# A change to a kernel

A Trainium2 kernel in raw Bass. Each change is traced through the code before it is run; then its result is given, and at the end why.

## The inputs

From the reference program:

~~~python
D_MODEL = 1024
BATCH = 1
SEQ = 256
DEPTH = 1
NORM_EPS = 1e-6
GDN_HEADS = 4
GDN_HEAD_DIM = 128
GDN_WIDTH = GDN_HEADS * GDN_HEAD_DIM
GDN_CONV = 4
GDN_CHUNK = 64
NSA_HEADS = 8
NSA_KV_GROUPS = 2
NSA_GROUP_HEADS = NSA_HEADS // NSA_KV_GROUPS
NSA_HEAD_DIM = 64
NSA_WIDTH = NSA_HEADS * NSA_HEAD_DIM
NSA_KV_WIDTH = NSA_KV_GROUPS * NSA_HEAD_DIM
CMP_BLOCK = 32
CMP_STRIDE = 16
CMP_HIDDEN = 128
SEL_BLOCK = 64
SEL_COUNT = 16
WINDOW = 512
Q_BLOCK = 128
ROPE_THETA = 500000.0
ROPE_DIM = NSA_HEAD_DIM // 4
FORCED_SCORE = 1000.0
NEG_INF = -1e30
FFN_HIDDEN = -(-8 * D_MODEL // (3 * 256)) * 256
IN_SIZES = (3 * GDN_WIDTH, GDN_WIDTH, GDN_HEADS, GDN_HEADS,
            NSA_WIDTH, NSA_KV_WIDTH, NSA_KV_WIDTH, NSA_KV_WIDTH, NSA_KV_WIDTH, NSA_KV_WIDTH, NSA_KV_WIDTH,
            3 * NSA_HEADS, D_MODEL, D_MODEL)
IN_WIDTH = 4 * GDN_WIDTH + 2 * GDN_HEADS + NSA_WIDTH + 6 * NSA_KV_WIDTH + 3 * NSA_HEADS + 2 * D_MODEL
D_MIX = D_MODEL
HEAD_DIM = 64
TOP_K = 2
def setup_inputs(seed=0):
    out = dict(first_inputs(seed))
    for name, value in second_inputs(seed + 1).items():
        if name != "x":
            out[name + "_2"] = value
    return out
def setup_inputs(seed=0):
    import zlib
    import numpy as np
    out = dict(_drawn_inputs(seed))
    spreads = {}
    factors = {'cmp_pos_k': 8.0,
     'cmp_pos_v': 5.399,
     'f_b_in_2': 2.828,
     'f_freq_2': 3.152,
     'norm2_g_2': 3.166,
     'b_group_2': 5.32,
     'b_router_2': 6.145,
     'final_g_2': 2.954}
    for name, (base, spread) in spreads.items():
        noise = np.random.default_rng([zlib.crc32(name.encode()), seed]).standard_normal(out[name].shape)
        drawn = base * np.exp(spread * noise) if base else spread * noise
        out[name] = jnp.asarray(drawn.astype(out[name].dtype))
    for name, factor in factors.items():
        out[name] = (out[name] * factor).astype(out[name].dtype)
    return out
~~~

## The kernel

This version passes the check below. Parts that the changes do not touch are left out, as marked.

~~~python
from contextlib import ExitStack
import concourse.bass as bass
from concourse import mybir
F32 = mybir.dt.float32
I32 = mybir.dt.int32
ALU = mybir.AluOpType
ACT = mybir.ActivationFunctionType
AX_X = mybir.AxisListType.X
P = 128
T = 256
NB = T // P
D = 1024
KT = D // P
# ... lines 14 to 30 left out
NHT = DH2 // P
# ... lines 32 to 39 left out
BANK = 512
# ... lines 41 to 53 left out
C_FB = C_FBIAS + NHT
# ... lines 55 to 70 left out
SHARED = {
# ... lines 72 to 90 left out
    "mix_tensor": [("four_projected", 2), ("scale_wide", 1), ("four1_made", 4), ("four2_made", 1), ("fo_summed", 1), ("z_turned", 2),
# ... lines 92 to 94 left out
    "mix_vector": [("scale_spread", 1), ("z_ready", 1), ("fo_mean", 1), ("fo_normed", 1), ("prod_ready", 1), ("y_hy_ready", 1), ("hy_mean", 2),
# ... lines 96 to 100 left out
PLACE = {stage: (name, sum(n for _, n in stages[:i])) for name, stages in SHARED.items() for i, (stage, _) in enumerate(stages)}
def since(stage, n):
    return PLACE.get(stage, (stage, 0))[1] + n
# ... lines 104 to 116 left out
def two_layer_program(nc, dram, dump=None):
    with ExitStack() as ctx:
        sig = Signals(nc, ctx)
# ... lines 120 to 189 left out
        turned = lambda q, part: sum(b + 1 for b, _, _ in JOBS[:q]) + part
# ... lines 191 to 200 left out
        K_LO, K_HI = slice(0, KT // 2), slice(KT // 2, KT)
# ... lines 202 to 223 left out
        h_block = lambda k, b: hT[:, (K_LO, K_HI)[k], TOK[b]]
        def in_block(c, k, h):
            return ring[:, c % 4, :].rearrange("p (k n) -> p k n", n=BANK)[:, (K_LO, K_HI)[k], h * 256:(h + 1) * 256]
# ... lines 227 to 262 left out
        zT = m_unit[1].rearrange("p (c t) -> p c t", t=T)
# ... lines 264 to 274 left out
        y_fo = silu_z.rearrange("p b n -> p (b n)").rearrange("p (c t) -> p c t", t=T)
# ... lines 276 to 329 left out
        def item_steps(pe):
# ... lines 331 to 338 left out
            def turn(bank, part):
                for c in range(2):
                    m = pe.transpose(ps[:, bank, c * P:(c + 1) * P], part[:, c * P:(c + 1) * P], ident)
# ... lines 342 to 344 left out
            def gate_up(w, tiles=range(KT)):
                for k in tiles:
# ... lines 347 to 409 left out
        stream = [("w_in", n) for n in range(11)] + [("cmp", 0), ("branch", 0), ("branch", 1), ("w_out", 0), ("w_out", 1)]
        where = {what: (n % 4, n // 4 + 1) for n, what in enumerate(stream)}
        def arrived(eng, what):
            slot, use = where[what]
            eng.wait_ge(sig(f"slot{slot}_loaded"), 16 * use)
            return ring[:, slot, :]
        def wait_used(eng, what):
            kind, i = what
            name, n = {"w_in": ("qkv_projected", 2) if i < 1 else ("block_made", 7 * i) if i < 6 else ("projected", 2 * (i - 6) + 2), "cmp": ("hid_made", 1),
                       "branch": ("branch_made", 2 * i + 2), "w_out": ("w_out_made", i + 3)}[kind]
            eng.wait_ge(sig(name), since(name, n))
        @block.sync
        def _(sp):
            sp.dma_start(x[:, 0, :], dram["x"][:, 0, :]).then_inc(sig("x0_loaded"), 16)
            sp.dma_start(squares[:, IDENT, :], dram["squares"][:, IDENT, :]).then_inc(sig("ident_loaded"), 16)
            sp.dma_start(cols, dram["cols"]).then_inc(sig("cols_loaded"), 16)
            sp.dma_start(x[:, 1, :], dram["x"][:, 1, :]).then_inc(sig("x1_loaded"), 16)
            for n, what in enumerate(stream):
                slot, use = where[what]
                if n >= 4:
                    wait_used(sp, stream[n - 4])
                dst = ring[:, slot, :]
                kind, i = what
                if kind == "w_in" and i == 6:
# ... lines 434 to 440 stand in the diff
                elif kind == "cmp":
                    src = dram["cmp_w1"].rearrange("p v a n -> p (v a n)")
                elif kind == "branch":
                    src = dram["w_branch"][i].rearrange("p k n -> p (k n)")
                else:
                    src = dram["w_out"][i].rearrange("p k n -> p (k n)")
                sp.dma_start(dst, src).then_inc(sig(f"slot{slot}_loaded"), 16)
                if n == 2:
                    sp.dma_start(squares[:, 1:, :], dram["squares"][:, 1:, :]).then_inc(sig("squares_loaded"), 16)
                if n == 1:
                    sp.dma_start(rows, dram["rows"]).then_inc(sig("rows_loaded"), 16)
                    sp.dma_start(rope, dram["rope"]).then_inc(sig("nsa_const_loaded"), 16)
                    sp.dma_start(vis, dram["vis"]).then_inc(sig("nsa_const_loaded"), 16)
                    sp.dma_start(cmp_w2, dram["cmp_w2"]).then_inc(sig("nsa_const_loaded"), 16)
                    sp.dma_start(filt_in, dram["filt_in"]).then_inc(sig("filter_small_loaded"), 16)
                    sp.dma_start(filt_mid, dram["filt_mid"].rearrange("p a n -> p (a n)")).then_inc(sig("filter_small_loaded"), 16)
                    sp.dma_start(w_route_wide, dram["w_route"]).then_inc(sig("mix_const_loaded"), 16)
            sp.wait_ge(sig("o_made"), N_CHUNK)
            for name, dst in (("dft_fwd", own[:, 0, :]), ("dft_par", own[:, 1, 0:2 * T]), ("decay", own[:, 4, :])):
                sp.dma_start(dst, dram[name].rearrange("p a n -> p (a n)")).then_inc(sig("filter_loaded"), 16)
            sp.dma_start(filt_out, dram["filt_out"]).then_inc(sig("filter_loaded"), 16)
            wait_used(sp, ("branch", 0))
            def load_gate_up(n):
                sp.dma_start(ring[:, n % 3, :], dram["w_gu"][n].rearrange("p k h n -> p (k h n)")).then_inc(sig(f"gu{n % 3}_loaded"), 16)
            def load_down(n):
                sp.dma_start(dn_home[n], dram["w_dn"][n].rearrange("p f n -> p (f n)")).then_inc(sig(f"dn{n // 2}_loaded"), 16)
            def load_in2(c):
                slot = IN2_SLOTS[c]
                sp.dma_start(ring[:, slot, :], dram["w_in2"][c].rearrange("p k n -> p (k n)")).then_inc(sig(f"slot{slot}_loaded"), 16)
            load_gate_up(0)
            sp.wait_ge(sig("ob_turned"), NB)
            sp.dma_start(emb, dram["emb"]).then_inc(sig("filter_small_loaded"), 16)
            wait_used(sp, ("branch", 1))
            for name, dst in (("dft_inv", own[:, 2, :]), ("dft_time", own[:, 3, :])):
                sp.dma_start(dst, dram[name].rearrange("p a n -> p (a n)")).then_inc(sig("mix_const_loaded"), 16)
# ... lines 476 to 506 left out
            for half, slot in enumerate(OUT2_SLOTS):
                sp.wait_ge(sig("last_product"), since("last_product", 7))
                sp.dma_start(ring[:, slot, :], dram["w_out2"][half].rearrange("p k n -> p (k n)")).then_inc(sig(f"slot{slot}_loaded"), 16)
            def load_part(par, expert, n, slot, signal=None):
                src = dram["w_exp"][expert].rearrange("p i n -> p (i n)")[:, n * 4096:(n + 1) * 4096] if isinstance(expert, int) \
                    else dram["w_exp"][bass.ds(expert, 1)].rearrange("e p i n -> p (e i n)")[:, n * 4096:(n + 1) * 4096]
                sp.dma_start(ring[:, slot, :], src).then_inc(sig(signal or f"item{par}_{n}_loaded"), 16)
# ... lines 514 to 520 left out
            def load_spare(n, first, end, to):
                src = dram["w_exp"][SPARE_ITEM].rearrange("p i n -> p (i n)")[:, n * 4096 + first * DE:n * 4096 + end * DE]
                sp.dma_start(to, src).then_inc(sig("spare_loaded"), 16)
            sp.wait_ge(sig("u2_projected"), 6)
            for n, slot in enumerate(FIRST_SLOTS):
# ... lines 526 to 531 left out
            gate = dram["w_exp"][EXTRA_ITEM].rearrange("p i n -> p (i n)")
# ... lines 533 to 537 left out
            down = dram["w_exp"][SPARE_ITEM].rearrange("p i n -> p (i n)")[:, 8192:12288]
# ... lines 539 to 557 left out
            last = dram["w_exp"][LAST].rearrange("p i n -> p (i n)")
# ... lines 559 to 574 left out
            for i in range(1, 3):
                at = slice((i + 1) * 1024, (i + 2) * 1024)
                sp.dma_start(ring[:, ITEM_SLOTS[1][1], at], last[:, 4096:8192][:, at]).then_inc(sig(f"last_up{i}_loaded"), 16)
            sp.wait_ge(sig("item_down_made"), N_EXP - 2)
            for i in range(2):
                sp.dma_start(ring[:, ITEM_SLOTS[1][2], i * 2048:(i + 1) * 2048], last[:, 8192 + i * 2048:8192 + (i + 1) * 2048])\
                  .then_inc(sig(f"last_down{i}_loaded"), 16)
# ... lines 582 to 584 left out
            with sp.If(n_over > 0):
                with sp.Fori(0, n_over) as i:
                    sp.wait_ge(sig("over_next"), i + 1)
                    expert = sp.value_load(table_i[0:1, bass.ds(i, 1)], min_val=0, max_val=N_EXP - 1)
                    for n, slot in enumerate(ITEM_SLOTS[0]):
                        sp.dma_start(ring[:, slot, :], dram["w_exp"][bass.ds(expert, 1)].rearrange("e p i n -> p (e i n)")[:, n * 4096:(n + 1) * 4096])\
                          .then_inc(sig("over_loaded"), 16)
            for half in range(2):
                for b, signal in ((1, "out_vector"), (0, "out_scalar")):
                    at = slice(half * BANK, (half + 1) * BANK)
                    sp.wait_ge(sig(signal), half + 1)
                    sp.dma_start(dram["out"][:, b, at], x[:, b, at]).then_inc(sig("out_stored"), 16)
            sp.wait_ge(sig("out_stored"), 16 * 2 * NB)
        @block.gpsimd
        def _(pool):
# ... lines 600 to 602 left out
            for t in (inv, invT):
                for r in DIAGONAL:
                    pool.tensor_copy(t[r].rearrange("p b h n -> p (b h) n"), spread(ident[r, r], 1, NB * H_GDN)).then_inc(sig("inverse_started"), 1)
# ... lines 606 to 609 left out
        def _(pe):
            def transposes(bank, sources, signal):
                for n, s in enumerate(sources):
                    m = pe.transpose(ps[:, bank, n * P:(n + 1) * P], s, ident)
                m.then_inc(sig(signal), 1)
# ... lines 615 to 619 left out
            def project_block(c, b):
                w = arrived(pe, ("w_in", c)).rearrange("p (k n) -> p k n", n=BANK)
                width = 288 if c == 6 else BANK
                n = 2 * (c - 6) + b
                if n >= 4:
                    pe.wait_ge(sig("projected_out"), n - 3)
# ... lines 626 to 629 left out
            def project(c):
                for b in range(NB):
                    project_block(c, b)
            def last_gate(b, bank, first, end):
                w = arrived(pe, ("w_in", 10)).rearrange("p (k n) -> p k n", n=BANK)
                for k in range(first, end):
                    m = pe.matmul(ps[:, bank, :], hT[:, k, b * P:(b + 1) * P], w[:, k, :], start=(k == 0), stop=(k == KT - 1))
                if end == KT:
                    m.then_inc(sig("projected"), 1)
            def keep_busy(widths):
                for width in widths:
                    pe.matmul(ps[:, 7, 0:width], zeros[:, 0:P], zeros[:, 0:width], start=True, stop=True)
            pe.wait_ge(sig("warm_ready"), since("warm_ready", 1))
            keep_busy((BANK, BANK, BANK))
            pe.wait_ge(sig("ident_loaded"), 16)
            for b in range(NB):
                if b:
                    keep_busy((BANK,))
                pe.wait_ge(sig(f"x{b}_loaded"), 16)
                for half in range(2):
# ... lines 650 to 669 stand in the diff
                    out = in_bank(c, bank)
                    for k in range(KT // 2):
                        lhs = left[:, k, i * P:(i + 1) * P] if c < 3 else left[:, k, :]
                        m = pe.matmul(out[:, i * P:(i + 1) * P] if c < 3 else out, lhs, right[:, k, :],
                                      start=start and i == 0 and k == 0, stop=(k == KT // 2 - 1), skip_group_check=True)
                m.then_inc(sig("block_made"), 1)
            def project_blocks(c):
                summed, copied = 4 * (c - 1), 3 * (c - 1)
                arrived(pe, ("w_in", c))
                if c < 3:
                    a, b = (lambda row, k: in_block(c, k, row)), h_block
                    left, right = in_sums[c], h_right
                else:
                    a, b = (lambda row, k: h_block(k, row)), (lambda k, col: in_block(c, k, col))
                    left, right = h_left, in_sums[c]
                if c == 1:
                    pe.wait_ge(sig("h_scaled"), since("h_scaled", 1))
                elif c == 2:
                    pe.wait_ge(sig("qkv_out"), 2)
                else:
# ... lines 690 to 721 left out
                    pe.matmul(pair(6)[:, b, h, :], beta_lhs[:, b, h, :], ident, start=True, stop=True)
            pe.wait_ge(sig("projected_out"), 2)
            gt = g_tok.rearrange("p b h -> p (b h)")
            pe.matmul(ps[:, 2, 0:8], sq(CUM), gt, start=True, stop=True)
            pe.matmul(ps[:, 2, 8:16], sq(SAME), gt, start=True, stop=True).then_inc(sig("gc_ready"), 1)
            project_block(7, 1)
            pe.wait_ge(sig("gc_read"), since("gc_read", 1))
            project(8)
            pe.wait_ge(sig("kb_ready"), since("kb_ready", 1))
            pe.wait_ge(sig("gc_out"), since("gc_out", 1))
            for b in range(NB):
                for h in range(H_GDN):
                    pe.matmul(pair(4)[:, b, h, :], kT[:, b, h, :], kbT[:, b, h, :], start=True, stop=True)
                    m = pe.matmul(pair(6)[:, b, h, :], kT[:, b, h, :], qT[:, b, h, :], start=True, stop=True)
            m.then_inc(sig("kk_ready"), 1)
            project_block(9, 0)
            for n, (src, done) in enumerate(((kT, "a_ready"), (vT, "qk_ready"))):
                pe.wait_ge(sig(done), since(done, 1))
                for b in range(NB):
                    for h in range(H_GDN):
# ... lines 742 to 750 stand in the diff
                    for s in range(2):
                        for g in range(NSA_G):
                            for b in range(NB):
                                for l2 in range(2):
                                    at = (2 * s + g) * P + b * CHUNK
                                    m = pe.matmul(ps[l2 * NSA_D:(l2 + 1) * NSA_D, 7, at:at + CHUNK], nsa[:, b, 8 + 2 * s + g, :],
                                                  ident[:, l2::2], start=True, stop=True)
                    m.then_inc(sig("pairs_made"), 1)
                    for b in range(NB):
                        transposes(4 + b, [nsa[:, b, 2 * r:2 * r + 2, :].rearrange("p h d -> p (h d)") for r in range(NSA_R)], "nq_turned")
                    transposes(6, [nsa[:, b, h:h + 2, :].rearrange("p h d -> p (h d)") for h in (12, 16) for b in range(NB)], "nk_turned")
                elif t == 1:
                    w1 = arrived(pe, ("cmp", 0)).rearrange("p (s a n) -> p s a n", s=2, a=CMP_A)
                    pe.wait_ge(sig("pairs_ready"), since("pairs_ready", 1))
                    pe.wait_ge(sig("nq_ready"), since("nq_ready", 2))
                    for i in range(CMP_A // 2):
                        for j in range(4):
                            s, a = j // 2, 2 * i + j % 2
                            m = pe.matmul(ps[32 * j:32 * (j + 1), 4, 0:P], pairs_all[:, s, a, :], w1[:, s, a, :],
                                          start=(i == 0), stop=(i == CMP_A // 2 - 1))
# ... lines 771 to 817 left out
                    for g in range(NSA_G):
                        gp = slice(g * NSA_D, (g + 1) * NSA_D)
                        m = pe.matmul(ps[:, 4 + g, rr * nk:(rr + 1) * nk], nqT[gp, 2 * half + rr, b * P:(b + 1) * P],
                                      nkT[gp, kind, 0:nk], start=True, stop=True)
                m.then_inc(sig("scores_made"), 1)
            def job_turn(q):
                b = JOBS[q][0]
                pe.wait_ge(sig("probs_ready"), q + 1)
                if q:
                    pe.wait_ge(sig("o_job_out"), q)
                else:
                    pe.wait_ge(sig("projected_out"), 9)
                for part in range(b + 1):
                    transposes(6 + part, [probs[q % 2][:, n * P:(n + 1) * P] for n in range(4 * part, 4 * part + 4)], "probs_turned")
            def job_output(q):
                b, kind, half = JOBS[q]
                for h in range(4):
                    if h in (0, 2):
                        pe.wait_ge(sig("probsT_ready"), turned(q, 1 + (h // 2) * b))
                    for kb in range(b + 1):
                        m = pe.matmul(ps[:, 6 + h // 2, (h % 2) * NSA_D:(h % 2 + 1) * NSA_D], probsT[:, h * (b + 1) + kb, :],
# ... lines 839 to 844 stand in the diff
                    last_gate(0, 6, *GATE_STEPS[n])
                for b in range(NB):
                    pe.wait_ge(sig("off_ready"), NB * n + b + 1)
                    if n:
                        pe.wait_ge(sig("inverse_ready"), NB * (n - 1) + b + 1)
                    for h in range(H_GDN):
# ... lines 851 to 857 stand in the diff
                        for r in DIAGONAL:
                            if n < N_LEVEL - 1:
                                pe.matmul(diag(2, b)[r, h, :], invT[r, b, h, :], mid[r, b, h, :], start=True, stop=True)
                            m = pe.matmul(diag(0, b)[r, h, :], mid[r, b, h, :], invT[r, b, h, :], start=True, stop=True)
                    m.then_inc(sig("step_made"), 1)
                attention_step(2 * n + 1)
            for b in range(NB):
                pe.wait_ge(sig("inverse_ready"), NB * (N_LEVEL - 1) + b + 1)
                for h in range(H_GDN):
                    for r in DIAGONAL:
                        m = pe.matmul(pair(0)[r, b, h, :], invT[r, b, h, :], vb[r, b, h, :], start=True, stop=True)
                m.then_inc(sig("uw_made"), 1)
            for b in range(NB):
                for h in range(H_GDN):
                    for n, r in enumerate(DIAGONAL):
                        m = pe.matmul(by_half(n)[:, b, h, :], kbg[r, b, h, :], invT[r, b, h, :], start=True, stop=True)
            m.then_inc(sig("uw_made"), 1)
            attention_step(2 * N_LEVEL)
            heads = range(H_GDN)
            for c in range(N_CHUNK):
                b, r = c // 2, slice(CHUNK * (c % 2), CHUNK * (c % 2) + CHUNK)
                if c:
                    attention_step(2 * N_LEVEL + 2 * c)
# ... lines 881 to 900 left out
                attention_step(2 * N_LEVEL + 2 * c + 1)
            pe.wait_ge(sig("o_copied"), since("o_copied", 1))
            for t, steps in zip(range(2 * N_LEVEL + 2 * N_CHUNK, OUTPUTS_TURNED), ((0, 1), (1, 5), (5, 6), (6, KT))):
                attention_step(t)
# ... lines 905 to 917 left out
            attention_step(OUTPUTS_TURNED)
# ... lines 919 to 921 left out
            attention_step(OUTPUTS_TURNED + 1)
# ... lines 923 to 926 left out
            pe.wait_ge(sig("projected_out"), 11)
# ... lines 928 to 974 left out
            for ct in range(NHT):
                m = pe.matmul(ps[:, 3, ct:ct + 1], kern_abs[:, 0, 0, ct * P:(ct + 1) * P], cols[:, C_ONE:C_ONE + 1], start=True, stop=True)
# ... lines 977 to 999 left out
            def gate_up(n):
                w, s, done = gu_weights(n), gu_sums(n), 3 * (n - 1)
                main, p2, p5, p3 = (made_half(n, j) for j in range(4))
                pe.wait_ge(sig(f"gu{n % 3}_loaded"), 16 * (n // 3 + 1))
# ... lines 1004 to 1007 left out
                product(main, w[:, K_LO, 0, :], hT[:, K_LO, TOK[0]], True)
# ... lines 1009 to 1021 left out
            def down(n, order):
# ... lines 1023 to 1025 left out
                pe.wait_ge(sig(f"dn{n // 2}_loaded"), 32 if n < N_FC - 1 else 16)
# ... lines 1027 to 1038 left out
            for n in range(N_FC - 1):
                down(n, (2, 3, 4, 5, 1, 6, 7))
            down(N_FC - 1, (1, 6, 7, 5, 2, 3, 4))
            def mix_weights(slot):
                pe.wait_ge(sig(f"slot{slot}_loaded"), 16 * (len(stream) // 4 + 1 if slot < 4 else 1))
            pe.wait_ge(sig("filter_loaded"), 64)
            pe.wait_ge(sig("low_banks_read"), since("low_banks_read", 1))
            pe.wait_ge(sig("kern_split"), since("kern_split", 1))
            for b in range(NB):
                for i in range(2):
                    m = pe.matmul(ps[:, 2 * b + i, :], dft_par[:, b, i * P:(i + 1) * P], kern[:, i, b, :], start=True, stop=True)
            m.then_inc(sig("kernF_made"), 1)
            for b in range(NB):
                pe.wait_ge(sig("x3_step"), b + 1)
                for half in range(2):
                    transposes(4 + 2 * b + half, [x[:, b, (4 * half + n) * P:(4 * half + n + 1) * P] for n in range(4)], "x3_turned")
            def project_fourier():
                mix_weights(IN2_SLOTS[3])
                w = ring[:, IN2_SLOTS[3], :].rearrange("p (k n) -> p k n", n=BANK)
                for b in range(NB):
                    pe.wait_ge(sig("h3_ready"), since("h3_ready", 2 * b + 2))
# ... lines 1060 to 1065 stand in the diff
                mix_weights(slot)
                w = ring[:, slot, :].rearrange("p (k n) -> p k n", n=BANK)
                if n in (2, 3):
                    pe.wait_ge(sig("four_ready"), since("four_ready", n - 1))
# ... lines 1070 to 1075 stand in the diff
                                      start=(k == 0), stop=(k == KT - 1))
                m.then_inc(sig("u2_projected"), 1)
            def project_mixed(banks, tiles, src, first, last):
                for b, half in banks:
                    mix_weights(OUT2_SLOTS[half])
                    w = ring[:, OUT2_SLOTS[half], :].rearrange("p (k n) -> p k n", n=BANK)
                    for k in tiles:
                        m = pe.matmul(ps[:, 4 + 2 * b + half, :], src[:, k % NHT, b * P:(b + 1) * P], w[:, k, :],
                                      start=first and k == tiles[0], stop=last and k == tiles[-1], skip_group_check=True)
                return m
            project_fourier()
            pe.wait_ge(sig("kernF_ready"), since("kernF_ready", 1))
            pe.wait_ge(sig("scale_spread"), since("scale_spread", 1))
            for b in range(NB):
                m = pe.matmul(ps[:, 3, b * P:(b + 1) * P], spread_scale[:, b, :], ident, start=True, stop=True)
            m.then_inc(sig("scale_wide"), 1)
            project_hyena(0)
            project_hyena(1)
            pe.wait_ge(sig("mix_const_loaded"), 48)
            pe.wait_ge(sig("four_ready"), since("four_ready", NB))
            pe.wait_ge(sig("scale_ready"), since("scale_ready", 1))
            for ct in range(NHT):
                for b in range(NB):
                    m = pe.matmul(ps[:, ct, :], u_four[:, b, ct * P:(ct + 1) * P], dft_time[:, b, :], start=(b == 0), stop=(b == NB - 1))
                m.then_inc(sig("four1_made"), 1)
            project_hyena(2)
            project_hyena(3)
            pe.wait_ge(sig("four1_ready"), since("four1_ready", NHT))
            for ct in range(NHT):
                at = ps[:, ct // 2, (ct % 2) * T:(ct % 2 + 1) * T]
                pe.matmul(at, sq(DFT_C), four1[:, ct, 0:T], start=True, stop=False)
                m = pe.matmul(at, sq(DFT_S), four1[:, ct, T:2 * T], start=False, stop=True)
            m.then_inc(sig("four2_made"), 1)
            project_hyena(4)
            pe.wait_ge(sig("fo_squared"), since("fo_squared", 1))
            for half in range(2):
# ... lines 1112 to 1121 stand in the diff
                for b in range(NB):
                    m = pe.matmul(ps[:, f, :], dft_fwd[:, b, f * P:(f + 1) * P], z_tok[:, b, :], start=(b == 0), stop=(b == NB - 1))
# ... lines 1124 to 1136 stand in the diff
                m = pe.matmul(ps[:, 2 + half, :], sq(SAME), y_sq_hy[:, half * BANK:(half + 1) * BANK], start=True, stop=True)
            m.then_inc(sig("hy_summed"), 1)
            project_mixed([(1, 1)], range(NHT, KT), y_fo, True, False).then_inc(sig("y_fo_used"), 1)
            every = [(b, half) for b in range(NB) for half in range(2)]
            for k in range(2):
                pe.wait_ge(sig("hy_normed"), since("hy_normed", k + 1))
                project_mixed(every, range(k, k + 1), y_hy, False, False)
            pe.wait_ge(sig("hy_normed"), since("hy_normed", 4))
            for half, b in SIDES:
                project_mixed([(b, half)], range(2, 4), y_hy, False, True).then_inc(sig("out2_made"), 1)
            for n, (half, b) in enumerate(SIDES):
                    pe.wait_ge(sig("x4_summed"), n + 1)
                    transposes(2 * half + b, [x[:, b, (4 * half + n) * P:(4 * half + n + 1) * P] for n in range(4)], "x4_turned")
            for b in range(NB):
                for half in range(2):
                    if b == 0:
                        pe.wait_ge(sig("h4_scalar"), half + 1)
                    else:
                        pe.wait_ge(sig("h4_ready"), since("h4_ready", half + 1))
                    for k in range(4 * half, 4 * half + 4):
# ... lines 1157 to 1187 left out
            def item(par, n, tiles, gu_loaded, down_slot, down_loaded, first=False):
# ... lines 1189 to 1191 left out
                item_gate_up(tiles).then_inc(sig("item_gu_made"), 1)
# ... lines 1193 to 1220 left out
            def last_item(par, n):
# ... lines 1222 to 1224 left out
                for i, tiles in enumerate((range(4), range(4, 6), range(6, KT))):
                    pe.wait_ge(sig(f"last_up{i}_loaded"), 16)
                    m = item_gate_up(w, tiles)
# ... lines 1228 to 1235 left out
                for i in range(2):
                    pe.wait_ge(sig(f"last_down{i}_loaded"), 16)
# ... lines 1238 to 1276 left out
        def _(act):
# ... lines 1278 to 1281 left out
            for b in range(NB):
                act.wait_ge(sig(f"x{b}_loaded"), 16)
# ... lines 1284 to 1289 left out
            for c in IN_BLOCKS:
                for j, after in enumerate((1, 3, 5)):
# ... lines 1292 to 1306 left out
            for b in range(NB):
# ... lines 1308 to 1310 left out
                act.activation(ctl[:, b, 28:32], ps[:, 2 + b, 284:288], ACT.Copy).then_inc(sig("projected_out"), 1)
# ... lines 1312 to 1319 left out
            def merge_gates(first, end):
                for n in range(first, end):
                    branch, half, b = (n - 8) // 4, (n - 8) // 2 % 2, n % 2
                    columns_out(n, merge[:, b, branch, half * BANK:(half + 1) * BANK], ACT.Sigmoid).then_inc(sig("projected_out"), 1)
# ... lines 1324 to 1330 left out
            def attention_step(t):
                if t == 0:
                    for b in range(NB):
                        act.wait_ge(sig("nq_turned"), since("nq_turned", b + 1))
                        act.activation(nqT[:, :, b * P:(b + 1) * P], ps[:, 4 + b, :].rearrange("p (r t) -> p r t", t=P), ACT.Copy)\
                           .then_inc(sig("nq_ready"), 1)
                    act.wait_ge(sig("nk_turned"), since("nk_turned", 1))
                    act.activation(nkT.rearrange("p s t -> p (s t)"), ps[:, 6, :], ACT.Copy).then_inc(sig("nk_ready"), 1)
                elif t == 1:
                    act.wait_ge(sig("hid_made"), since("hid_made", 1))
                    act.activation(hid_part, ps[:, 4, 0:P], ACT.Copy).then_inc(sig("hid_ready"), 1)
                elif t == 2:
                    act.wait_ge(sig("hid_zeroed"), since("hid_zeroed", 1))
                    act.wait_ge(sig("hid_made"), since("hid_made", 2))
                    act.activation(hid[:, :, :, 0:N_CMP], ps[:, 5, 0:2 * NSA_G * N_CMP].rearrange("p (s g n) -> p s g n", s=2, n=N_CMP),
                                   ACT.Silu).then_inc(sig("hid_ready"), 1)
                elif t == 5:
                    act.wait_ge(sig("s_cmp_ready"), 1)
                    act.activation(p_cmp, p_cmp, ACT.Exp, scale=float(NSA_D) ** -0.5).then_inc(sig("exp_cmp_ready"), 1)
                elif t == 6:
                    act.wait_ge(sig("p_cmp_turned"), 1)
                    act.activation(p_cmpT.rearrange("p b t -> p (b t)"), ps[:, 7, 0:256], ACT.Copy).then_inc(sig("p_cmpT_ready"), 1)
                elif t == 9:
                    job_exp(0)
                elif t >= FIRST_TURN and (t - FIRST_TURN) % 2 == 0:
                    q = (t - FIRST_TURN) // 2
                    for part in range(JOBS[q][0] + 1):
                        act.wait_ge(sig("probs_turned"), turned(q, part + 1))
                        act.activation(probsT[:, 4 * part:4 * part + 4, :], ps[:, 6 + part, :].rearrange("p (h n) -> p h n", n=P), ACT.Copy)\
                           .then_inc(sig("probsT_ready"), 1)
                    if q + 1 < N_JOB:
                        job_exp(q + 1)
# ... lines 1363 to 1370 left out
            for n in range(N_LEVEL):
# ... lines 1372 to 1374 left out
                if n == 4:
                    act.wait_ge(sig("projected"), since("projected", 9))
                    act.activation(merge[:, 0, 1, BANK:], ps[:, 6, :], ACT.Copy).then_inc(sig("projected_out"), 1)
                attention_step(2 * n)
                attention_step(2 * n + 1)
# ... lines 1380 to 1384 left out
            for n, r in enumerate(DIAGONAL):
                act.activation(wT[:, :, :, r], by_half(n), ACT.Copy).then_inc(sig("uw_ready"), 1)
            for t in range(2 * N_LEVEL, 2 * (N_LEVEL + N_CHUNK)):
                attention_step(t)
# ... lines 1389 to 1392 left out
            attention_step(2 * (N_LEVEL + N_CHUNK))
            root(o_ss, "o_mean", 1, "o_root")
            for t in range(2 * (N_LEVEL + N_CHUNK) + 1, OUTPUTS_TURNED):
                attention_step(t)
            act.wait_ge(sig("o_turned"), 1)
            act.activation(oaT.rearrange("p h (b t) -> p b h t", b=NB), pair(0), ACT.Copy).then_inc(sig("oa_ready"), 1)
            for t in range(OUTPUTS_TURNED, FILL_STEPS):
                attention_step(t)
            act.wait_ge(sig("projected_out"), 9)
            act.activation(merge[:, 0, 1, BANK:], merge[:, 0, 1, BANK:], ACT.Sigmoid).then_inc(sig("projected_out"), 1)
            act.wait_ge(sig("projected"), since("projected", 10))
            act.activation(merge[:, 1, 1, BANK:], ps[:, 3, :], ACT.Sigmoid).then_inc(sig("projected_out"), 1)
# ... lines 1405 to 1435 left out
            for n in range(1, N_FC):
                made, summed = 7 * (n - 1), 2 * (n - 1)
                for j, after in enumerate((1, 3, 5)):
# ... lines 1439 to 1464 left out
            for ct in range(NHT):
                act.wait_ge(sig("four1_made"), since("four1_made", ct + 1))
                act.activation(four1[:, ct, :], ps[:, ct, :], ACT.Copy).then_inc(sig("four1_ready"), 1)
            act.wait_ge(sig("four2_made"), since("four2_made", 1))
            act.activation(y_fo, ps[:, 0:2, :].rearrange("p b (c t) -> p (b c) t", t=T), ACT.Copy).then_inc(sig("y_fo_ready"), 1)
            act.wait_ge(sig("y_fo_ready"), since("y_fo_ready", 1))
            act.activation(y_sq_fo, y_fo.rearrange("p c t -> p (c t)"), ACT.Square).then_inc(sig("fo_squared"), 1)
            act.wait_ge(sig("fo_mean"), since("fo_mean", 1))
            act.activation(root_fo, root_fo, ACT.Sqrt).then_inc(sig("fo_root"), 1)
            for b in range(NB):
                act.wait_ge(sig("z_turned"), since("z_turned", b + 1))
                act.activation(z_tok[:, b, :], ps[:, 4 + b, :], ACT.Copy).then_inc(sig("z_tok_ready"), 1)
            for n, f in enumerate((0, 2, 1, 3)):
# ... lines 1478 to 1481 left out
            for n in range(2):
                part = root_hy[:, n * BANK:(n + 1) * BANK]
                act.wait_ge(sig("hy_mean"), since("hy_mean", n + 1))
                act.activation(part, part, ACT.Sqrt).then_inc(sig("hy_root"), 1)
# ... lines 1486 to 1549 left out
            for half in range(2):
                part = x[:, 0, half * BANK:(half + 1) * BANK]
                act.activation(part, part, ACT.Copy, scale=stat[:, 0:1]).then_inc(sig("out_scalar"), 1)
        @block.vector
        def _(dve):
# ... lines 1555 to 1596 left out
            def weight_sums(c, j):
                if j == 0:
                    arrived(dve, ("w_in", c))
# ... lines 1600 to 1612 left out
            arrived(dve, ("w_in", 1))
# ... lines 1614 to 1631 left out
            def conv_step(group, k):
                for ct in range(4 * group, 4 * group + 4):
                    tap = cols[:, C_CONV + k * CT + ct:C_CONV + k * CT + ct + 1]
                    src = raw[:, ct, k:k + T]
                    if k == 0:
                        ins = dve.tensor_scalar(convT[:, ct, :], src, tap, None, ALU.mult)
                    else:
                        ins = dve.scalar_tensor_tensor(convT[:, ct, :], src, tap, convT[:, ct, :], ALU.mult, ALU.add)
# ... lines 1640 to 1644 left out
            for c in IN_BLOCKS:
# ... lines 1646 to 1652 left out
                one, two, three = (as_home(c, part) for part in in_part)
# ... lines 1654 to 1684 left out
            dve.wait_ge(sig("projected_out"), 2)
# ... lines 1686 to 1711 left out
            dve.wait_ge(sig("projected_out"), 2)
# ... lines 1713 to 1745 left out
            dve.wait_ge(sig("inverse_started"), 4)
# ... lines 1747 to 1750 left out
            def attention_step(t):
# ... lines 1752 to 1836 left out
            for n in range(N_LEVEL):
                attention_step(2 * n)
# ... lines 1839 to 1850 left out
                attention_step(2 * n + 1)
            dve.wait_ge(sig("uw_ready"), 1)
            dve.tensor_copy(vnew[0:CHUNK, 0], uu[0:CHUNK, 0]).then_inc(sig("vnew_ready"), 1)
            attention_step(2 * N_LEVEL)
            for c in range(N_CHUNK):
                b, r = c // 2, slice(CHUNK * (c % 2), CHUNK * (c % 2) + CHUNK)
                if c:
                    attention_step(2 * N_LEVEL + 2 * c)
# ... lines 1859 to 1876 left out
                attention_step(2 * N_LEVEL + 2 * c + 1)
            attention_step(2 * (N_LEVEL + N_CHUNK))
# ... lines 1879 to 1884 left out
            attention_step(2 * (N_LEVEL + N_CHUNK) + 1)
# ... lines 1886 to 1888 left out
            for t in range(2 * (N_LEVEL + N_CHUNK) + 2, FILL_STEPS):
                attention_step(t)
# ... lines 1891 to 1906 left out
            for n in range(3):
# ... lines 1908 to 1912 left out
                for part in (TWO_PI_HI, TWO_PI_MID, TWO_PI_LO):
                    link(dve.scalar_tensor_tensor(arg, turns_, -part, arg, ALU.mult, ALU.add))
# ... lines 1915 to 1940 left out
            dve.reciprocal(filt_norm, ps[:, 3, 0:NHT])
            def gate_sums(n, j):
                w, s = gu_weights(n), gu_sums(n)
                gate_lo, gate_hi, up_lo, up_hi = w[:, K_LO, 0, :], w[:, K_HI, 0, :], w[:, K_LO, 1, :], w[:, K_HI, 1, :]
                if j == 0:
                    dve.wait_ge(sig(f"gu{n % 3}_loaded"), 16 * (n // 3 + 1))
# ... lines 1947 to 1965 left out
            h = lambda k, b: hT[:, (K_LO, K_HI)[k], TOK[b]]
# ... lines 1967 to 1970 left out
            def down_sums(n, j):
                w, ws, g, gs = dn_weights(n), dn_sums(n), gated[n], gated_sums(n)
                if j == 0:
                    dve.wait_ge(sig(f"dn{n // 2}_loaded"), 32 if n < N_FC - 1 else 16)
# ... lines 1975 to 2079 left out
            def hyena_out(n):
                pr = HYENA_PAIRS[n]
                dve.wait_ge(sig("u2_projected"), n + 1)
                dve.tensor_tensor(u2[:, 2 * pr:2 * pr + 2, 1:T + 1], ps[:, hyena_bank(n), :].rearrange("p (c t) -> p c t", t=T),
                                  spread(wide_scale, 1, 2), ALU.mult).then_inc(sig("u2_out"), 1)
            def short_conv(first, n):
                for k in range(3):
                    for ct in range(first, first + n):
                        tap = cols[:, C_CONV2 + k * CT + ct:C_CONV2 + k * CT + ct + 1]
                        if k == 0:
                            ins = dve.tensor_scalar(conv2[:, ct, :], u2[:, ct, 0:T], tap, cols[:, C_CONVB2 + ct:C_CONVB2 + ct + 1],
                                                    ALU.mult, ALU.add)
                        else:
                            ins = dve.scalar_tensor_tensor(conv2[:, ct, :], u2[:, ct, k:k + T], tap, conv2[:, ct, :], ALU.mult, ALU.add)
                    link(ins)
            def head_norms(y, part, gains):
                link(dve.reciprocal(part, part))
                for ct in range(y.shape[1]):
                    ins = dve.scalar_tensor_tensor(y[:, ct, :], y[:, ct, :], cols[:, gains + ct:gains + ct + 1], part[:, ct * T:(ct + 1) * T],
# ... lines 2099 to 2105 left out
            dve.wait_ge(sig("u2_out"), 2)
            short_conv(NHT, NHT)
            hyena_out(2)
            hyena_out(3)
            dve.wait_ge(sig("u2_out"), 4)
            short_conv(2 * NHT, NHT)
            dve.tensor_tensor(zT, zT, conv2[:, 2 * NHT:3 * NHT, :], ALU.mult).then_inc(sig("z_ready"), 1)
# ... lines 2113 to 2116 left out
            head_norms(y_fo, root_fo, C_MIXG + NHT).then_inc(sig("fo_normed"), 1)
            hyena_out(5)
            dve.wait_ge(sig("z_turned"), since("z_turned", 2))
            for ct in range(NHT):
                ins = dve.tensor_scalar(zT[:, ct, :], zT[:, ct, :], cols[:, C_FBIAS + ct:C_FBIAS + ct + 1], None, ALU.mult)
# ... lines 2122 to 2135 left out
            dve.wait_ge(sig("u2_out"), 6)
            short_conv(0, NHT)
            dve.wait_ge(sig("conv_made"), since("conv_made", 1))
            for ct in range(NHT):
                ins = dve.scalar_tensor_tensor(y_hy[:, ct, :], ps[:, ct // 2, (ct % 2) * T:(ct % 2 + 1) * T], filt_norm[:, ct:ct + 1],
                                               zT[:, ct, :], ALU.mult, ALU.add)
            link(ins)
            dve.tensor_tensor(y_hy, y_hy, conv2[:, 0:NHT, :], ALU.mult).then_inc(sig("y_hy_ready"), 1)
            dve.wait_ge(sig("hy_summed"), since("hy_summed", 1))
            for n in range(2):
                part = root_hy[:, n * BANK:(n + 1) * BANK]
                dve.tensor_scalar(part, ps[:, 2 + n, :], 1.0 / NSA_D, EPS, ALU.mult, ALU.add).then_inc(sig("hy_mean"), 1)
            for ct in range(NHT):
                dve.wait_ge(sig("hy_root"), since("hy_root", ct // 2 + 1))
                head_norms(y_hy[:, ct:ct + 1], root_hy[:, ct * T:(ct + 1) * T], C_MIXG + ct).then_inc(sig("hy_normed"), 1)
            dve.wait_ge(sig("x3_ready"), NB)
            for n, (half, b) in enumerate(SIDES):
# ... lines 2153 to 2325 left out
            for half in range(2):
                part = x[:, 1, half * BANK:(half + 1) * BANK]
                dve.tensor_scalar(part, part, stat[:, 1:2], None, ALU.mult).then_inc(sig("out_vector"), 1)
# ... lines 2329 to 2387 left out
def _layout(np, x):
    f = lambda n: np.asarray(x[n], np.float32)
    feat = lambda v: v.reshape(-1, P).T
    tiles = lambda w: w.reshape(w.shape[0] // P, P, w.shape[1]).transpose(1, 0, 2)
    w = f("w_in")[0]
# ... lines 2393 to 2397 left out
    out = {"w_in": cols.reshape(KT, P, -1, BANK).transpose(2, 1, 0, 3)}
# ... lines 2399 to 2401 left out
    out["w_branch"] = np.stack([tiles(f("w_branch_gdn")[0]), tiles(f("w_branch_nsa")[0])])
# ... lines 2403 to 2412 left out
    to = np.arange(2 * n_blocks)[None]
# ... lines 2414 to 2430 left out
    out["w_route"] = np.concatenate([tiles(router).reshape(P, -1), np.zeros((P, 64 - N_GRP - N_EXP), np.float32)], 1)
# ... lines 2432 to 2436 left out
def kernel(**inputs):
# ... lines 2438 to 2442 left out
    dram = {k: nc.dram_tensor(k, a.shape, F32, kind="ExternalInput").ap() for k, a in arrays.items()}
    dram["out"] = nc.dram_tensor("out", (P, NB, D), F32, kind="ExternalOutput").ap()
    two_layer_program(nc, dram)
    r = run(nc, [arrays], core_ids=[0])
    return r.results[0]["out"].transpose(1, 0, 2).reshape(1, T, D)
~~~

## The check

Each version is built for the chip and then run in the instruction-level simulator with its race detector on. The run must end, and the outputs must be finite and agree with the reference within bounds. A version can fail by a data race, a semaphore race, a deadlock, NaN or inf, wrong values, a read of memory that it has not written, or a refusal by the build. The simulator fills memory that was never written with NaN and refuses most reads of bytes that still belong to an earlier tile.

## Change 1, to the kernel above

~~~diff
--- before.py
+++ after.py
@@ -434,7 +434,9 @@
                     dst = dst.rearrange("p (k n) -> p k n", n=BANK)[:, :, 0:288]
                     src = dram["w_in"][i][:, :, 0:288]
                 elif n == 0:
-                    sp.dma_start(dst[:, 0:2048], dram["w_in"][0][:, K_LO].rearrange("p k n -> p (k n)")).then_inc(sig("w_in0_loaded"), 16)
+                    for q in range(2):
+                        sp.dma_start(dst[:, q * 1024:(q + 1) * 1024], dram["w_in"][0][:, 2 * q:2 * q + 2].rearrange("p k n -> p (k n)"))\
+                          .then_inc(sig(f"w_in0_{q}_loaded"), 16)
                     dst, src = dst[:, 2048:], dram["w_in"][0][:, K_HI].rearrange("p k n -> p (k n)")
                 elif kind == "w_in":
                     src = dram["w_in"][i].rearrange("p k n -> p (k n)")
@@ -650,20 +652,21 @@
                     transposes(2 * b + half, [x[:, b, (4 * half + n) * P:(4 * half + n + 1) * P] for n in range(4)], "x_turned")
             keep_busy((T,))
             pe.wait_ge(sig("h_ready"), since("h_ready", 4))
-            pe.wait_ge(sig("w_in0_loaded"), 16)
             w = ring[:, 0, :].rearrange("p (k n) -> p k n", n=BANK)
-            for part in range(2):
-                if part:
+            for part, tiles in enumerate((range(0, 2), range(2, 4), range(4, KT))):
+                if part < 2:
+                    pe.wait_ge(sig(f"w_in0_{part}_loaded"), 16)
+                else:
                     pe.wait_ge(sig("x_spread"), since("x_spread", 1))
                     for b in range(NB):
                         m = pe.matmul(ps[:, 6, b * P:(b + 1) * P], x_spread[:, b, :], ident, start=True, stop=True)
                     m.then_inc(sig("x_widened"), 1)
                     arrived(pe, ("w_in", 0))
                 for ct in range(4):
-                    for k in range(4 * part, 4 * part + 4):
+                    for k in tiles:
                         m = pe.matmul(ps[:, 4 + ct // 2, (ct % 2) * T:(ct % 2 + 1) * T], w[:, k, ct * P:(ct + 1) * P], h_raw[:, k, :],
                                       start=(k == 0 and ct % 2 == 0), stop=(k == KT - 1), skip_group_check=True)
-                    if part and ct % 2:
+                    if part == 2 and ct % 2:
                         m.then_inc(sig("qkv_projected"), 1)
             def block_product(c, bank, left, right, start):
                 for i in range(2 if c < 3 else 1):
@@ -742,9 +745,7 @@
                         m = pe.transpose(pair(4 + 2 * n)[:, b, h, :], src[:, b, h, :], ident)
                 m.then_inc(sig("kv_turned"), 1)
             project_block(9, 1)
-            pe.wait_ge(sig("projected_out"), 8)
             pe.wait_ge(sig("kd_ready"), since("kd_ready", 1))
-            pe.wait_ge(sig("inverse_started"), 4)
             def attention_step(t):
                 if t == 0:
                     pe.wait_ge(sig("roped"), since("roped", 1))
@@ -839,6 +840,9 @@
                                       nsa[:, kb, 14 + 4 * kind + h // 2, :], start=(kb == 0), stop=(kb == b))
                 m.then_inc(sig("o_job_made"), 1)
             GATE_STEPS = {2: (0, 3), 3: (3, 6), 4: (6, KT)}
+            attention_step(0)
+            pe.wait_ge(sig("projected_out"), 8)
+            pe.wait_ge(sig("inverse_started"), 4)
             for n in range(N_LEVEL):
                 if n in GATE_STEPS:
                     pe.wait_ge(sig("nk_ready"), since("nk_ready", 1))
@@ -851,7 +855,8 @@
                         for r in DIAGONAL:
                             m = pe.matmul(diag(0, b)[r, h, :], off_of(n)[r, b, h, :], inv[r, b, h, :], start=True, stop=True)
                     m.then_inc(sig("mid_made" if n else "step_made"), 1)
-                attention_step(2 * n)
+                if n:
+                    attention_step(2 * n)
                 for b in range(NB if n else 0):
                     pe.wait_ge(sig("mid_ready"), NB * (n - 1) + b + 1)
                     for h in range(H_GDN):
@@ -1060,6 +1065,11 @@
                     for k in range(KT):
                         m = pe.matmul(ps[:, 4 + b, :], hT[:, k, b * P:(b + 1) * P], w[:, k, :], start=(k == 0), stop=(k == KT - 1))
                     m.then_inc(sig("four_projected"), 1)
+            def turn_z():
+                pe.wait_ge(sig("z_ready"), since("z_ready", 1))
+                pe.wait_ge(sig("u2_out"), 4)
+                for b in range(NB):
+                    transposes(4 + b, [zT[:, ct, b * P:(b + 1) * P] for ct in range(NHT)], "z_turned")
             def project_hyena(n):
                 pr = HYENA_PAIRS[n]
                 slot = IN2_SLOTS[pr // 2]
@@ -1070,6 +1080,8 @@
                 if n >= 4:
                     pe.wait_ge(sig("u2_out"), n - 3)
                 for i in range(2):
+                    if n == 5 and i:
+                        turn_z()
                     ct = 2 * pr + i
                     for k in range(KT):
                         m = pe.matmul(ps[:, hyena_bank(n), i * T:(i + 1) * T], w[:, k, (ct % 4) * P:(ct % 4 + 1) * P], hT[:, k, :],
@@ -1112,10 +1124,6 @@
                 m = pe.matmul(ps[:, 2 + half, :], sq(SAME), y_sq_fo[:, half * BANK:(half + 1) * BANK], start=True, stop=True)
             m.then_inc(sig("fo_summed"), 1)
             project_hyena(5)
-            pe.wait_ge(sig("z_ready"), since("z_ready", 1))
-            pe.wait_ge(sig("u2_out"), 4)
-            for b in range(NB):
-                transposes(4 + b, [zT[:, ct, b * P:(b + 1) * P] for ct in range(NHT)], "z_turned")
             pe.wait_ge(sig("z_tok_ready"), since("z_tok_ready", NB))
             pe.wait_ge(sig("fo_mean"), since("fo_mean", 1))
             for f in (0, 2, 1, 3):
@@ -1124,13 +1132,15 @@
                 m.then_inc(sig("zF_made"), 1)
             pe.wait_ge(sig("u2_out"), 6)
             pe.wait_ge(sig("fo_normed"), since("fo_normed", 1))
-            project_mixed([(0, 0), (0, 1)], range(NHT, KT), y_fo, True, False)
+            project_mixed([(0, 0)], range(NHT, KT), y_fo, True, False)
+            project_mixed([(0, 1)], range(NHT, KT)[:3], y_fo, True, False)
             pe.wait_ge(sig("prod_ready"), since("prod_ready", 1))
             for ct in range(NHT):
                 for f in range(4):
                     m = pe.matmul(ps[:, ct // 2, (ct % 2) * T:(ct % 2 + 1) * T], prodF[:, f, ct * P:(ct + 1) * P],
                                   dft_inv[:, f, :], start=(f == 0), stop=(f == 3))
             m.then_inc(sig("conv_made"), 1)
+            project_mixed([(0, 1)], range(NHT, KT)[3:], y_fo, False, False)
             project_mixed([(1, 0)], range(NHT, KT), y_fo, True, False)
             pe.wait_ge(sig("hy_squared"), since("hy_squared", 1))
             for half in range(2):
~~~

### Trace

1. Hunks in order.
- Sync: the first half of `w_in` block 0 becomes two DMAs of 1024 columns into ring slot 0, on `w_in0_0_loaded` and `w_in0_1_loaded`.
- PE, block 0: two parts become three (k 0-1, 2-3, 4-7), PSUM banks 4 and 5, with the `x_spread` product (bank 6) in the last part.
- PE: waits on `projected_out` 8 and `inverse_started` 4 leave the place before `attention_step`.
- PE: `attention_step(0)` (banks 4-7) runs before the level loop, followed by those two waits.
- PE: the loop skips step 0 at n = 0.
- PE: new `turn_z` (banks 4, 5; `z_turned`), called inside `project_hyena(5)` and removed after it.
- PE: the `(0, 1)` product (bank 5) is split into k 4-6 before the convolution and k 7 after it.

2. DMA ranges. q=0 writes `dst[:, 0:1024]` from k tiles 0:2, which is 2*512 = 1024 columns; q=1 writes 1024:2048 from 2:4. The rest, `dst[:, 2048:]` from `K_HI`, signals `slot0_loaded`. Together they cover all 4096 columns once. Each new semaphore gets a single DMA of 16, so a wait for 16 can be met only by the full transfer; the Trainium skill's DMA page says only the full 16 means that the data landed. One name disappears and two appear. Whether `Signals` still has a free semaphore lies in the omitted lines 104 to 116; growth is one.

3. Three parts of block 0. Part 0 waits `w_in0_0_loaded` and reads k 0, 1; part 1 waits `w_in0_1_loaded` and reads k 2, 3; part 2 reaches `arrived(pe, ("w_in", 0))` before k 4-7. Does any start flag clear a running sum? `start=(k == 0 and ct % 2 == 0)` fires only in part 0, at ct 0 (bank 4) and ct 2 (bank 5). At ct 1, k 0, the bits of its columns are clear, so it overwrites; k 1 adds. Parts 1 and 2 have no start and add. The PSUM page of the Trainium skill states this per-bank clear and the overwrite on a clear bit. `stop` falls at k 7.

4. Increments. `part == 2 and ct % 2` holds at ct 1 and 3: two increments of `qkv_projected`, as `("qkv_projected", 2)` in `wait_used` needs. Bank 6 is written once and `x_widened` once. The count is unchanged.

5. `attention_step(0)` early: operands. It waits `roped`, then reads `nsa`. The projected columns of `nsa` come from early blocks; PE has passed `projected_out` 2, and 4 inside `project_block(9, 1)` (n = 7, n-3 = 4). The step reads neither `inv` nor `merge`. Does it need `projected_out` 8 for its banks? It writes 7, 4, 5, 6. Projection n = 0, 1 is read from `ps[:, 2 + b, ...]`, while `pair(4)` and `pair(6)` are in use between project blocks, so the projections sit in the lower banks; the exact expression is left out. The lower banks are first rewritten by `diag(0, b)`, after the moved waits on `projected_out` 8 and `inverse_started` 4 (2 tensors * 2 diagonals = 4).

6. Do banks 4-7 still hold unread `kv_turned` results? The transposes put k in `pair(4)` and v in `pair(6)`. Formerly PE also passed `off_ready` 1 and 2 before this step; now only `kd_ready` and `roped` stand before it. PE does not use `kd` in the step, so the retained `kd_ready` acts as a release of those banks. The readers of the v half are in omitted DVE or ACT lines; whether each precedes `kd_ready` or `roped` cannot be read. This is the open risk, with no printed line that shows a late reader.

7. Cycle check for the move. PE now waits `roped` before giving the first `step_made`. Could `roped` need `step_made`? DVE calls `attention_step(2 * n)` at the head of its level loop, ahead of the omitted lines 1839 to 1850 that handle the products. In the old order PE waited `off_ready` before the step, and also `inverse_started`, which is the Pool's. The producer of `roped` is not printed, but nothing printed makes it follow a level product. ACT's step 0 waits `nq_turned`, which now comes sooner.

8. Loop trips. n=0: products into `diag(0, b)`, `step_made`, no step 0, then `attention_step(1)`. n=1: `attention_step(2)` and `(3)`; n=4 runs 8 and 9. Each step runs exactly once, so `pairs_made`, `nq_turned` (2) and `nk_turned` (1) keep their counts. `last_gate(0, 6, ...)` at n=2 still waits `nk_ready` before bank 6.

9. `turn_z` in `project_hyena(5)`. At entry PE waits `u2_out` 2. At i=0, eight matmuls fill the first 256 columns of `hyena_bank(5)`; then the transposes write banks 4 and 5; i=1 fills the other columns. Is `hyena_bank(5)` 4 or 5? Its definition is omitted. Projections 2 and 3 wait `four_ready` 1 and 2, whose projections use `ps[:, 4 + b, :]`, so they take 4 and 5; 4 and 5 wait `u2_out` 1 and 2, the reads of projections 0 and 1, hence other banks. `u2_out` 4 then frees banks 4 and 5. The start of i=1 clears bits but not the finished data of i=0.

10. Can the wait inside projection 5 lock? `z_ready` is incremented by DVE after `hyena_out(2)`, `hyena_out(3)` and `short_conv(2 * NHT, NHT)`, all satisfied by u2 projections 1 to 4. DVE waits for projection 6 only in the later `hyena_out(5)`. PE has already signalled `fo_summed`, so the head norm before `hyena_out(5)` is not blocked by `turn_z`. DVE rescales `zT` only after `z_turned` 2. No cycle.

11. Shared counts. In `SHARED`, `fo_summed` precedes `z_turned` in `mix_tensor`; PE still issues it first, and `zF_made` after. `u2_projected` is waited with raw n+1 and is separate. The variable `m` after `turn_z` is the last matmul of i=1, since `transposes` has its own `m`.

12. Split mixing product. `range(4, 8)[:3]` is 4, 5, 6: start at 4 in bank 4+0+1 = 5. Convolution products use banks 0 and 1. Then `[3:]` is 7 alone, `first` False, adding in bank 5 where the bits are set. Nothing starts in bank 5 between. `y_fo` remains needed by the later `(1, 0)` and `(1, 1)` products, before `y_fo_used`, so its bytes are still held; the weights of half 1 are read later too, by `(1, 1)`. The sum and its order are unchanged.

13. Weighing. The weights, accumulation flags, semaphore counts and `turn_z` all close. The riskiest new access is `attention_step(0)` writing banks 4-7 without `off_ready`; `pe.wait_ge(sig("kd_ready"), since("kd_ready", 1))`, kept in front of it together with `roped`, is the line that closes it, provided that the omitted v reader precedes one of them. If not, the failure would be a race on bank 6 or 7. The printed lines give no fault, so a pass is forecast.

Verdict before the run: it passes the check (chance of passing: 78 in 100).

### Result

The version passed the check. It also gave the right result on a Trainium2 chip.

## Why change 1 passed

A near version failed with a semaphore race:

~~~text
SemaphoreRace: PE (I-364) waits for semaphore $104 w_in0_loaded >= 16, which can be met by SP (I-56) (incremented it to 16) and also by SP (I-57) (incremented it to 32): on hardware the wait may pass after either.
~~~

From that version to this one:

~~~diff
--- before.py
+++ after.py
@@ -437,5 +437,5 @@
                     for q in range(2):
                         sp.dma_start(dst[:, q * 1024:(q + 1) * 1024], dram["w_in"][0][:, 2 * q:2 * q + 2].rearrange("p k n -> p (k n)"))\
-                          .then_inc(sig("w_in0_loaded"), 16)
+                          .then_inc(sig(f"w_in0_{q}_loaded"), 16)
                     dst, src = dst[:, 2048:], dram["w_in"][0][:, K_HI].rearrange("p k n -> p (k n)")
                 elif kind == "w_in":
@@ -656,5 +656,5 @@
             for part, tiles in enumerate((range(0, 2), range(2, 4), range(4, KT))):
                 if part < 2:
-                    pe.wait_ge(sig("w_in0_loaded"), 16 * part + 16)
+                    pe.wait_ge(sig(f"w_in0_{part}_loaded"), 16)
                 else:
                     pe.wait_ge(sig("x_spread"), since("x_spread", 1))
~~~

The change splits one load into two DMAs that are in flight together, and PE reads the first part before the second is waited for. The line that keeps this right is `.then_inc(sig(f"w_in0_{q}_loaded"), 16)`, matched by `pe.wait_ge(sig(f"w_in0_{part}_loaded"), 16)`: each wait has one DMA that can meet it.

The near version put both DMAs on `w_in0_loaded` and waited for `16 * part + 16`. Its message names the pair: PE (I-364) waits for 16, which SP (I-56) or SP (I-57) can meet. Nothing on SP stands between the two transfers, so issue order does not settle which lands first. The rule comes from the message, and the Trainium skill's DMA page gives the mechanism: with two DMAs in flight on one semaphore, the later one's early engine completions can fill the count before the earlier has landed. PE could then read k tiles 0 and 1 of ring slot 0 while they are stale. That outcome on a chip was not run; the version with separate semaphores did give the right result there.

The other moves (`attention_step(0)`, `turn_z`, the split mixing product) also passed, but the near version's message says nothing about them.

The trace in hindsight. The forecast was right. Step 2 decided it: "Each new semaphore gets a single DMA of 16, so a wait for 16 can be met only by the full transfer" is the exact property that the near version lacked.

The recounts hold: 2*512 = 1024 columns, two `qkv_projected` increments, `inverse_started` 2 * 2 = 4, and mixing tiles 4, 5, 6 then 7.

Step 5 (banks of the early projections), step 6 (reader of the v half), step 7 (producer of `roped`) and step 9 (`hyena_bank(5)`) rested on left-out lines. The pass settles for the simulator that none of these races or locks, and that enough semaphores were free (step 2). Step 13 ranked the bank reuse as riskiest; the near version failed at the split load instead.

To carry over. When one DMA is split so that a consumer can start on the first piece, check that each piece still in flight has its own semaphore; a rising threshold on a shared one does not identify which piece landed.
